# A change to a kernel

A Trainium2 kernel in raw Bass. Each change is traced through the code before it is run; then its result is given, and at the end why.

## The inputs

From the reference program:

~~~python
D_MODEL = 1024
BATCH = 1
SEQ = 256
DEPTH = 2
N_EVEN = (DEPTH + 1) // 2
N_ODD = DEPTH // 2
HEAD_DIM = 64
ATT_HEADS = D_MODEL // (2 * HEAD_DIM)
ATT_WIDTH = ATT_HEADS * HEAD_DIM
ROPE_DIM = HEAD_DIM // 4
ROPE_THETA = 500000.0
DILATED_BRANCHES = ((128, 1), (512, 4), (2048, 16))
ATT_BLOCK = 128
NEG_INF = -1e30
SSM_WIDTH = D_MODEL - ATT_WIDTH
SSM_GROUP = 16
SSM_GROUPS = SSM_WIDTH // SSM_GROUP
SSM_STATE = 64
EVEN_IN = 3 * ATT_WIDTH + SSM_WIDTH
LRU_WIDTH = D_MODEL
LRU_BLOCKS = 4
LRU_BLOCK_DIM = LRU_WIDTH // LRU_BLOCKS
CONV_WIDTH = 4
RG_C = 8.0
FFN_HIDDEN = -(-8 * D_MODEL // (3 * 256)) * 256
NORM_EPS = 1e-6
GRID_W = 64
ROPE_THETA_2 = 10000.0
Q_BLOCK = 128
EPS = 1e-6
N_MIXERS = 2
N_MEM = 256
MEM_HEADS = 4
MEM_HEAD_DIM = 128
MEM_W = MEM_HEADS * MEM_HEAD_DIM
MLA_HEADS = 8
MLA_Q_RANK = 384
MLA_KV_RANK = 256
MLA_NOPE = 128
MLA_ROPE = 64
MLA_V = 128
MLA_IN_W = MLA_Q_RANK + MLA_KV_RANK + MLA_ROPE
GQA_HEADS = 8
GQA_KV_HEADS = 2
GQA_HEAD_DIM = 128
def setup_inputs(seed=0):
    out = dict(first_inputs(seed))
    for name, value in second_inputs(seed + 1).items():
        if name != "x":
            out[name + "_2"] = value
    return out
def setup_inputs(seed=0):
    import zlib
    import numpy as np
    out = dict(_drawn_inputs(seed))
    spreads = {}
    factors = {'s5_a_re': 8.0,
     'rg_conv_b': 2.902,
     'rg_b_r': 8.0,
     'rg_b_i': 8.0,
     'mem_norm_2': 8.0,
     'norm_mix_2': 6.133,
     'memq_norm_2': 8.0,
     'memk_norm_2': 8.0,
     'mla_q_a_norm_2': 8.0,
     'mla_kv_a_norm_2': 8.0,
     'mla_q_norm_2': 8.0,
     'mla_k_norm_2': 8.0,
     'gqa_q_norm_2': 8.0,
     'gqa_k_norm_2': 8.0}
    for name, (base, spread) in spreads.items():
        noise = np.random.default_rng([zlib.crc32(name.encode()), seed]).standard_normal(out[name].shape)
        drawn = base * np.exp(spread * noise) if base else spread * noise
        out[name] = __import__('jax').numpy.asarray(drawn.astype(out[name].dtype))
    for name, factor in factors.items():
        out[name] = (out[name] * factor).astype(out[name].dtype)
    return out
~~~

## The kernel

This version passes the check below. Parts that the changes do not touch are left out, as marked.

~~~python
import numpy as np
import concourse.bass as bass
from concourse import mybir
from collections import namedtuple
from contextlib import ExitStack
F = 2816
CH = 2048
NR = 3
NW = 3
EV_OUT = (0, 2, 4, 6)
def cut(name, lead, k0, nk, cols):
    return ("mat", name, lead, k0, nk, tuple(cols))
# ... lines 13 to 63 left out
def pack(inputs, order):
    out = np.zeros((len(order), 128, CH), np.float32)
    for n, pieces in enumerate(order):
        at = 0
# ... lines 68 to 98 left out
        elif name in ("s5_a_re", "s5_a_im"):
# ... lines 100 to 122 left out
def rope_tables(dim):
    row = np.repeat(np.arange(4, dtype=np.float32), 64)
# ... lines 125 to 127 left out
    cs, sn = [], []
# ... lines 129 to 155 left out
class Tally:
    def __init__(self):
        self.n = 0
    def up(self):
        self.n += 1
# ... lines 161 to 167 stand in the diff
    lama lamd zo zt xg conv cph cpl gt tg odth odaa b4 b1 b2 b3 b8 b9 b10
    mt mhi mlo msq qpr kz vm z nz gturn gout ct cth ctl gq kv kpp kpt qpp qpt"""
Signals = namedtuple("Signals", SIGNALS)
NAMED_RSTD = """row0 p10 p11 row1 p20 p21 row2 mem0 memk0 p30 p31 row3 p40 p41 row4
    zq zk mem1 zm pe memk1 qp n0 nk0 n1 nk1 row5 row6 g3 g2 g0 g1 row7"""
RSTD = numbered(NAMED_RSTD)
HSQ = counted(("memk0", 8), ("zq", 2), ("zk", 2), ("zm", 8), ("pe", 2), ("memk1", 8), ("qp", 2), ("n0", 8), ("nk0", 8),
              ("n1", 8), ("nk1", 8), ("g3", 8), ("g2", 4), ("g0", 8), ("g1", 8))
NZ = counted(*((n, 2) for n in "memk0 zq zk zm kp memk1 qp n0 nk0 n1 nk1 g3 g2 g0 g1".split()))
ZEV = counted(*((n, 2) for n in "za zb zc z2 z0 zk0 vt0 z1 zk1 vt1 g3 g2 g0 g1".split()))
GT = counted(("memk0", 2), ("qmt", 2), ("memk1", 2), ("qt0", 2), ("kt0", 2), ("qt1", 2), ("kt1", 2),
             ("g3", 2), ("g2", 1), ("g0", 2), ("g1", 2))
SO = dict(memk0=8, zq=20, zk=22, zm=26, pe=24, memk1=8, qp=42, n0=34, nk0=8, n1=34, nk1=8, g3=26, g2=20, g0=8, g1=34)
def program(nc, A, PLAN, NCH):
    f32, f32r, i32 = mybir.dt.float32, mybir.dt.float32r, mybir.dt.int32
    ALU, ACT, AX = mybir.AluOpType, mybir.ActivationFunctionType, mybir.AxisListType
    MUL, ADD, SUB = ALU.mult, ALU.add, ALU.subtract
# ... lines 185 to 190 left out
    with top:
        S = Signals(*[top.enter_context(nc.semaphore("s_" + n)) for n in SIGNALS.split()])
# ... lines 193 to 195 left out
        X = sb("X", [128, 2, 1024])
        HTh, HTl = sb("HTh", [128, 8, 256], f32r), sb("HTl", [128, 8, 256], f32r)
# ... lines 198 to 205 left out
        RAW = sb("RAW", [128, NR, CH])
        WH, WL = sb("WH", [128, NW, CH], f32r), sb("WL", [128, NW, CH], f32r)
# ... lines 208 to 210 left out
        st = sb("st", [128, 64])
        mh = sb("mh", [128, 16])
        YG = sb("YG", [128, 2, 1024])
        JK = sb("JK", [128, 1024])
        PS = top.enter_context(nc.psum_tensor("PS", [128, 8, 512], f32))
# ... lines 216 to 267 left out
        with ExitStack() as sc:
# ... lines 269 to 271 left out
            XC = sb("XC", [128, 8, 256])
# ... lines 273 to 276 left out
            HS, MN = XC, YG
            scope.pop()
        FB[1] = ffn_buffers("ffn1")
        with ExitStack() as sc:
# ... lines 281 to 287 left out
            ZA, ZB, ZC, ZD = (sb(f"Z{i}", [128, 2, 512]) for i in range(4))
# ... lines 289 to 314 left out
        WHEN = (3, 5, 5, 5, 5, 3, 3, 3)
# ... lines 316 to 320 left out
        def turn_n(ed, t, j):
            return 4 * ed + 2 * t + j + 1
        def htlo_n(ed, t, k):
            return 16 * ed + 8 * t + k + 1
# ... lines 325 to 328 left out
        HEADS2 = [dict(parts=[(QMT[:, h, :], KM[:, 0, h, :])], v=[VM[:, 0, kt, 128 * h:128 * h + 128] for kt in range(2)],
                       banks=(4, 5), at=128 * h) for h in range(4)]
        HEADS2 += [dict(parts=[(QTn[:, h, :], KTn[:, h, :]), (QTp[:, h, :], KPT[:, :])],
                        v=[VV[:, kt, 128 * h:128 * h + 128] for kt in range(2)],
                        banks=((6, 7), (4, 5))[h // 4], at=128 * (h % 4)) for h in range(8)]
        HEADS3 = [dict(parts=[(QMg[:, h, :], KM[:, 1, h, :])], v=[VM[:, 1, kt, 128 * h:128 * h + 128] for kt in range(2)],
                       banks=(4, 5), at=128 * h) for h in range(4)]
        HEADS3 += [dict(parts=[(QTg[:, h, :], KTg[:, h // 4, :])],
                        v=[Zg[2][:, kt, 256 + 128 * (h // 4):384 + 128 * (h // 4)] for kt in range(2)],
                        banks=((6, 7), (4, 5))[h // 4], at=128 * (h % 4)) for h in range(8)]
        def pe(e):
# ... lines 340 to 343 left out
            def transp(out, src):
                p = src.shape[0]
                return e.transpose(out, src, ident[0:p, 0:p])
            def product(c, out, src, k, t, w, start, stop):
                hi, lo = src
                ts = slice(128 * t, 128 * t + 128)
                return mm3(out, hi[:, k, ts], lo[:, k, ts], WH[:, c % NW, w], WL[:, c % NW, w], start, stop)
            def four(b, src, jp, before=None):
                for j in range(2):
                    for t in range(2):
                        if before:
                            before(j, t)
# ... lines 356 to 363 stand in the diff
                        k = 4 * j + i
# ... lines 365 to 386 stand in the diff
                k = 0
                for ci, c in enumerate(cs):
                    e.wait_ge(S.lo, c + 4)
                    last = min(k + per, nkt) - 1
                    while k <= last:
                        for t in range(2):
                            if before:
                                before(k, t)
                            w = slice(off + (k % per) * N, off + (k % per + 1) * N)
                            tk = product(c, PS[:, banks[t], 0:N], src, k, t, w, k == 0, k == nkt - 1)
                        if k == last:
                            tk.then_inc(keep or S.used, 1)
                        for fn in at[k] if at and k in at else ():
                            fn()
                        k += 1
                    if hook:
# ... lines 403 to 411 stand in the diff
                for ci, c in enumerate(cs[:-2]):
                    e.wait_ge(S.lo, c + 4)
                    before(ci)
                    for t in range(2):
                        for k in (2 * ci, 2 * ci + 1):
                            tk = both(c, k, t)
                    tk.then_inc(S.used, 1)
                    if ci == 0 and behind:
                        behind()
                for t in range(2):
                    for i in range(4):
                        c = cs[n - 2 + i // 2]
# ... lines 424 to 438 stand in the diff
                def fold(g):
                    b = 4 + g % 2
# ... lines 441 to 455 left out
                wide_mm(cs[22:], ed + 1, lambda k: ydst(f, k), lambda ci: e.wait_ge(S.ylo, fold_n(f, ci)), lambda: fold(10))
# ... lines 457 to 658 left out
            rows_mm(PLAN["ev_k"], 4, 8, 512, HT, (0, 1), k_free,
                    at={0: [lambda: b_u(1)], 1: [direct_terms], 3: [lambda: c_h(0)], 5: [lambda: b_u(2)]})
            rows_mm(PLAN["ev_v"], 4, 8, 512, HT, (2, 3), v_free,
                    at={0: [lambda: c_h(1), lambda: b_u(3)], 3: [q_turn], 5: [lambda: c_h(2)], 6: [k_turn]})
# ... lines 663 to 714 left out
            wide_mm(PLAN["od_out"], 3, lambda k: (YAh, YAl, k), lambda ci: e.wait_ge(S.b10, ci + 1),
                    free0=lambda: e.wait_ge(S.vm, 2))
            gain_turn(KZ, "memk0", (6, 7))
            ffn(1, 3, lambda: e.wait_ge(S.gout, GT["memk0"] + 2))
            def c_turn(ks, b):
                for i, k in enumerate(ks):
                    for t in range(2):
# ... lines 722 to 725 left out
                        src = ZA[:, t, 128 * k:128 * k + 128] if k < 3 else ZB[:, t, 128 * (k - 3):128 * (k - 3) + 128]
# ... lines 727 to 821 left out
            gain_turn(Zg[2], "g2", (2, 3), tiles=2)
            def fill3(h):
                if h == 0:
                    rows_mm(PLAN["gqa1"], 4, 8, 512, HT, (6, 7), evacuated("g0"))
                elif h == 3:
                    gain_turn(Zg[0], "g0", (2, 3), lambda jp: e.wait_ge(S.ptd, 12 + 3 - jp))
                elif h == 4:
                    gain_turn(Zg[1], "g1", (2, 3), lambda jp: e.wait_ge(S.ptd, 12 + 4) if jp else e.wait_ge(S.gout, GT["g0"] + 1))
            def ready3(h):
                if h == 0:
                    e.wait_ge(S.gout, GT["g3"] + 2)
                elif h == 4:
                    e.wait_ge(S.gout, GT["g0"] + 2)
                elif h == 8:
                    e.wait_ge(S.gout, GT["g1"] + 2)
            def tfree3(h):
                if h == 0:
                    e.wait_ge(S.gout, GT["g2"] + 1)
                elif h == 1:
                    e.wait_ge(S.z, ZEV["g2"] + 2)
                elif h == 3:
                    e.wait_ge(S.gout, GT["g0"] + 2)
                elif h == 4:
                    e.wait_ge(S.gout, GT["g1"] + 2)
            def pvfree3(h):
                if h == 4:
                    e.wait_ge(S.z, ZEV["g1"] + 2)
            attention(20, HEADS3, P3, PT3, Y3, ready3, fill3, tfree3, pvfree3)
            wide_mm(PLAN["out1"], 7, lambda k: (YAh, YAl, k), lambda ci: e.wait_ge(S.ol, 11 + ci) if ci < 4 else None)
            ffn(3, 7)
        def act(e):
# ... lines 853 to 865 stand in the diff
            GAINS = (("norm_mix_pre", 0), ("norm_ffn_pre", 0), ("norm_mix_pre", 8), ("norm_ffn_pre", 8),
                     ("norm_mix_2", 0), ("norm_ffn_2", 0), ("norm_mix_2", 8), ("norm_ffn_2", 8))
            def turn(ed, t, then=None):
                name, gi = GAINS[ed]
                ts = slice(128 * t, 128 * t + 128)
                for j in range(2):
                    e.wait_ge(S.turn, turn_n(ed, t, j))
                    for i in range(4):
                        k = 4 * j + i
                        tk = copy(HTh[:, k, ts], PS[:, 4 + 2 * t + j, 128 * i:128 * i + 128], col(name, gi + k))
# ... lines 876 to 894 stand in the diff
                row_squares(ed)
                feed(cs[0])
# ... lines 897 to 902 left out
            def wide_mm(cs, ed, behind=None, after=()):
                post = 1 <= ed <= 4
                for ci, c in enumerate(cs[:-2]):
                    if ci == 0 and behind:
                        behind()
                    feed(c)
                    if ci < len(after):
                        after[ci]()
# ... lines 911 to 922 stand in the diff
                def tanh(g):
                    p = FPAIRS[g % 3]
                    e.wait_ge(S.used, cs[2 * g + 1] + 1)
                    if g == 0:
                        e.wait_ge(S.rsx, f + 1)
                    for t in range(2):
                        if g > 1:
                            e.wait_ge(S.sg, gt_n(f, g - 2, t))
                        e.activation(TH[:, g % 2, t, :], PS[:, p[t], 0:256], ACT.Tanh, scale=st[:, 4 + t:5 + t]).then_inc(S.th, 1)
# ... lines 932 to 942 left out
                wide_mm(cs[22:], ed + 1, lambda: fold(10))
            def head_squares(name, zs, nh, d):
# ... lines 945 to 958 stand in the diff
            def gain_turn(name, dst, gain, bks, tiles=4):
                for jp in range(tiles // 2):
                    e.wait_ge(S.gturn, GT[name] + jp + 1)
                    copy(dst(2 * jp), pair(bks[jp]), gain).then_inc(S.gout, 1)
            def mem_hi(i):
                for j in range(4):
                    e.wait_ge(S.mt, 4 * i + j + 1)
                    for k in (2 * j, 2 * j + 1):
                        tk = copy(HTh[:, k, :], PS[:, 4 + j, 256 * (k % 2):256 * (k % 2) + 256], col("mem_norm_2", k))
                    tk.then_inc(S.mhi, 1)
            def mem_squares(i):
# ... lines 970 to 976 stand in the diff
            def mem_v(i, bks):
                for t in range(2):
                    copy(VM[:, i, t, :], PS[:, bks[t], :], st[:, 16 + t:17 + t]).then_inc(S.vm, 1)
# ... lines 980 to 982 left out
            e.wait_ge(S.fills, 1)
            copy(st[:, 62:64], mh[:, 0:2])
# ... lines 985 to 995 left out
            def angles(q):
# ... lines 997 to 1005 left out
                if q == 0:
                    e.wait_ge(S.fills, 3)
# ... lines 1008 to 1082 left out
            def attention0():
                for h in range(10):
                    if h < 8:
                        for t in range(2):
# ... lines 1087 to 1090 left out
                            e.activation(P0[:, h % 2, t, 0:n], SM0[:, h % 2, t, 0:n], ACT.Exp, bias=M0[:, h, t:t + 1], scale=-1.0,
                                         accum_out=den0[:, t, h:h + 1]).then_inc(S.ex, 1)
                    if 0 <= h - 1 < 8:
                        dst, src = PT0[:, (h - 1) % 2, :, :].rearrange("p t k -> p (t k)"), PS[:, 2 + (h - 1) % 2, :]
# ... lines 1095 to 1202 left out
            def mem_norm():
# ... lines 1204 to 1282 left out
            def attention(base, heads, P, M, den, fill):
                def scores(h):
# ... lines 1285 to 1287 left out
                    for t in range(2):
                        e.activation(P[:, h % 2, t, :], PS[:, h % 2, 256 * t:256 * t + 256], ACT.Exp, bias=M[:, h, t:t + 1],
                                     accum_out=den[:, t, h:h + 1]).then_inc(S.ex, 1)
# ... lines 1291 to 1327 left out
            e.wait_ge(S.hsq, HSQ["g3"] + 8)
# ... lines 1329 to 1333 left out
            e.wait_ge(S.hsq, HSQ["g2"] + 4)
            head_norm("g0", two(Zg[0]), 4, 128, "g0")
            def fill3(h):
# ... lines 1337 to 1339 left out
                elif h == 1:
                    feed(PLAN["gqa1"][1])
                    e.wait_ge(S.hsq, HSQ["g0"] + 8)
                    head_norm("g1", two(Zg[1]), 4, 128, "g1")
                elif h == 3:
                    gain_turn("g0", lambda j: QTg[:, j:j + 2, :], gqg[:, 1:2], (2, 3))
                elif h == 4:
                    gain_turn("g1", lambda j: QTg[:, 4 + j:6 + j, :], gqg[:, 1:2], (2, 3))
            attention(20, HEADS3, P3, M3, den3, fill3)
            wide_mm(PLAN["out1"], 7)
            ffn(3, 7)
            for t in range(2):
                e.wait_ge(S.x, x_n(8, t, 1))
                e.dma_start(A["out"][128 * t:128 * t + 128, 512:1024], X[:, t, 512:1024]).then_inc(S.c_o1, 16)
            e.wait_ge(S.c_o1, 32)
        def dve(e):
            n_split = [1]
# ... lines 1357 to 1367 stand in the diff
                    return e.tensor_tensor(out, src, hi.bitcast(f32), SUB)
                return e.scalar_tensor_tensor(out, src, gain, hi.bitcast(f32), MUL, SUB)
            GAINS = (("norm_mix_pre", 0), ("norm_ffn_pre", 0), ("norm_mix_pre", 8), ("norm_ffn_pre", 8),
                     ("norm_mix_2", 0), ("norm_ffn_2", 0), ("norm_mix_2", 8), ("norm_ffn_2", 8))
            def turn(ed, t, then=None):
                name, gi = GAINS[ed]
                ts = slice(128 * t, 128 * t + 128)
                for j in range(2):
                    e.wait_ge(S.hthi, turn_n(ed, t, j))
                    for i in range(4):
                        k = 4 * j + i
# ... lines 1379 to 1410 stand in the diff
                    feed(c)
                    if hook:
                        hook(ci)
            def wide_mm(cs, ed, behind=None, after=()):
                for ci, c in enumerate(cs[:-2]):
                    if ci == 0 and behind:
                        behind()
                    feed(c)
                    if ci < len(after):
# ... lines 1420 to 1429 stand in the diff
            def ffn(f, ed):
                cs = PLAN[FFNS[f]]
                TH, SG, AN = FB[f][2:]
                def gate(g):
                    p = FPAIRS[g % 3]
                    for t in range(2):
                        e.wait_ge(S.th, gt_n(f, g, t))
                        e.scalar_tensor_tensor(SG[:, g % 2, t, :], TH[:, g % 2, t, :], 1.0, PS[:, p[t], 0:256], ADD, MUL).then_inc(S.sg, 1)
# ... lines 1438 to 1447 left out
                e.wait_ge(S.rs, RSTD[f"row{ed}"])
                e.tensor_tensor(st[:, 6:8], st[:, 2:4], st[:, 2:4], MUL)
                e.tensor_scalar(st[:, 4:6], st[:, 2:4], 0.5, None, MUL).then_inc(S.rsx, 1)
# ... lines 1451 to 1456 left out
                wide_mm(cs[22:], ed + 1, lambda: fold(10))
            def mem_lo(i):
                for j in range(4):
# ... lines 1460 to 1472 stand in the diff
                    zv = z.rearrange("p (h d) -> p h d", d=d)
                    r = st[:, SO[name] + nh * n:SO[name] + nh * n + nh]
                    e.tensor_tensor(zv, zv, r.unsqueeze(2).to_broadcast([128, nh, d]), MUL).then_inc(S.nz, 1)
            def reduce_2pi(x, n):
                k = pd.n
                e.tensor_scalar(n, x, 1.0 / TWO_PI, MAGIC, MUL, ADD).then_inc(S.pd, pd.up())
                e.wait_ge(S.pd, pd.n)
                e.tensor_scalar(n, n, MAGIC, None, SUB).then_inc(S.pd, pd.up())
                for cc in (C1, C2, C3):
                    e.wait_ge(S.pd, pd.n)
                    e.scalar_tensor_tensor(x, n, -cc, x, MUL, ADD).then_inc(S.pd, pd.up())
# ... lines 1484 to 1506 left out
            e.wait_ge(S.pd, PD["g1"])
# ... lines 1508 to 1562 left out
            def table(q):
# ... lines 1564 to 1567 left out
                e.scalar_tensor_tensor(TN[:, :, :], Sn, MAGIC, C, SUB, SUB).then_inc(S.nr, 1)
# ... lines 1569 to 1571 left out
            def skip(q):
                two = lambda a: a.rearrange("p (t two) -> p two t", two=2)
                e.wait_ge(S.ch, q + 1)
                e.scalar_tensor_tensor(two(yq[:, q, :]), two(uT[:, q, :]), col("s5_d", q),
                                       PS[:, 7, 0:256].rearrange("p (two t) -> p two t", two=2), MUL, ADD).then_inc(S.ssm, 1)
            def rotate(q):
# ... lines 1578 to 1589 left out
                for r in range(2):
                    e.tensor_tensor(Gq[:, r, :, :], Gq[:, r, :, :], T2[:, 1 - r, :, :], SUB).then_inc(S.dv, dv.up())
                rotated[q] = dv.n
            def scan(q):
# ... lines 1594 to 1597 left out
                for r in range(2):
                    e.tensor_tensor_scan(flat(Gq[:, r, :, :]), flat(RT[:, 4 * q:4 * q + 4, :]), flat(Gq[:, r, :, :]), 0.0, MUL, ADD).then_inc(S.dv, dv.up())
                if q:
                    e.wait_ge(S.ch, q)
                e.wait_ge(S.dv, dv.n)
# ... lines 1603 to 1609 stand in the diff
            table(0)
            late_c()
# ... lines 1612 to 1643 left out
            def attention0():
# ... lines 1645 to 1654 left out
                for h in range(9):
                    step(h)
                    if h < 8:
                        for t in range(2):
# ... lines 1659 to 1663 left out
                            e.tensor_tensor_reduce(out=SM0[:, h % 2, t, 0:n], in0=PS[:, h % 2, 256 * t:256 * t + n], in1=cbias[:, t, 0:n],
                                                   scale=-1.0, scalar=3e38, op0=ADD, op1=ALU.min, accum_out=M0[:, h, t:t + 1]).then_inc(S.mx, 1)
# ... lines 1666 to 1736 left out
            e.tensor_scalar(L(3), L(2), 1.0 / 19, 1.0 / 17, MUL, ADD).then_inc(S.dv, dv.up())
            for m in (15, 13, 11, 9, 7, 5, 3, 1):
# ... lines 1739 to 1741 left out
                e.tensor_scalar(L(3), L(3), 1.0 / m, None, ADD).then_inc(S.dv, dv.up())
# ... lines 1743 to 1746 left out
            e.scalar_tensor_tensor(L(3), L(3), 2.0, L(4), MUL, ADD).then_inc(S.dv, dv.up())
# ... lines 1748 to 1766 left out
            feed(PLAN["rg1"][0])
            zeroed.append(gates_root(1))
# ... lines 1769 to 1777 stand in the diff
                for i, k in enumerate(ks):
# ... lines 1779 to 1785 stand in the diff
                    e.tensor_scalar(Z[:, t, 0:d], Z[:, t, 0:d], st[:, at:at + 1], None, MUL).then_inc(S.nz, 1)
            def rope_table(dst, tb, gr, d):
# ... lines 1788 to 1794 left out
            def rope(name, z, nh, d, t, tg, RP, RQ):
# ... lines 1796 to 1798 left out
                e.tensor_tensor(RP[:, 0:nh, :], zv, tg[:, 0, t, :].unsqueeze(1).to_broadcast([128, nh, d]), MUL).then_inc(S.dv, dv.up())
                for ax in range(2):
                    for f in range(2):
                        a, b = 2 * q * ax + q * f, 2 * q * ax + q * (1 - f)
                        e.tensor_tensor(RQ[:, 0:nh, a:a + q], zv[:, :, b:b + q],
                                        tg[:, 1, t, a:a + q].unsqueeze(1).to_broadcast([128, nh, q]), MUL).then_inc(S.dv, dv.up())
                e.wait_ge(S.dv, dv.n)
                e.tensor_tensor(zv, RP[:, 0:nh, :], RQ[:, 0:nh, :], ADD).then_inc(S.dv, dv.up())
                roped[0] = dv.n
                r = st[:, SO[name] + nh * t:SO[name] + nh * t + nh]
                e.wait_ge(S.rs, RSTD[name])
                e.wait_ge(S.dv, dv.n)
                e.tensor_tensor(zv, zv, r.unsqueeze(2).to_broadcast([128, nh, d]), MUL).then_inc(S.nz, 1)
            two = lambda Z: [Z[:, t, :] for t in range(2)]
            edge_mm(PLAN["mla_a"], 4)
            feed(PLAN["mla_a"][1])
# ... lines 1815 to 1821 stand in the diff
            table0 = dv.n
            rope_table(tg[:, 1, :, :, :], tb, GR[:, 1, :], 64)
# ... lines 1824 to 1828 left out
            feed(PLAN["mla_c"][0])
            mem_lo(1)
# ... lines 1831 to 1860 stand in the diff
            def attention(base, heads, M, den, PT, Y, fill):
                for h in range(14):
                    if h < 12:
                        e.wait_ge(S.qk, base + h + 1)
                        e.tensor_reduce(M[:, h, :], PS[:, h % 2, :].rearrange("p (t k) -> p t k", t=2), AX.X, ALU.max,
# ... lines 1866 to 1872 left out
                    if h >= 2 and (h - 2) % 4 == 3:
                        g = (h - 2) // 4
                        n0 = 2 + 2 * ((base - 8) // 4 + g)
                        bk = heads[4 * g]["banks"]
                        divide(0, slice(4 * g, 4 * g + 4), Y, den, bk, (0, 0), 512, 128, 2 * (base + 4 * g + 4), base + 4 * g + 4, n0 if g else 0)
# ... lines 1878 to 1888 stand in the diff
            attention(8, HEADS2, M2, den2, PT2, Y2, fill2)
            wide_mm(PLAN["out0"], 5)
# ... lines 1891 to 1895 left out
            e.wait_ge(S.c_gr, 32)
            for i in range(2):
# ... lines 1898 to 1913 stand in the diff
                if h == 0:
# ... lines 1915 to 1930 stand in the diff
            def mem_rows():
                for t in range(2):
                    e.dma_start(MN[:, t, :], A["mem"][128 * t:128 * t + 128, :]).then_inc(S.c_mem, 16)
            e.memset(mh[:, :], -0.5).then_inc(S.fills, 1)
            e.wait_ge(S.fills, 1)
            e.memset(hp[:, 0:1], TWO_PI / 4).then_inc(S.fills, 1)
            e.memset(hp[:, 1:2], MAGIC).then_inc(S.fills, 1)
            e.wait_ge(S.pd, PD["R2"])
            for q in range(4):
                e.tensor_copy(RT[:, 4 * q:4 * q + 4, :].rearrange("p (b h) t -> p b h t", b=2),
# ... lines 1941 to 1947 stand in the diff
            e.tensor_tensor(CFe[:, 0, :, :], CFo[:, 0, :, :], ar, MUL).then_inc(S.pp, 1)
            e.tensor_tensor(CP_[:, :, :], CFo[:, 1, :, :], ai, MUL).then_inc(S.pp, 1)
            e.wait_ge(S.pp, PP["e2"])
            e.tensor_tensor(CFe[:, 0, :, :], CFe[:, 0, :, :], CP_[:, :, :], ADD).then_inc(S.pp, 1)
# ... lines 1952 to 1954 left out
            e.tensor_tensor(CFe[:, 1, :, :], CFe[:, 1, :, :], CQ_[:, :, :], SUB).then_inc(S.pp, 1)
            ropes = Tally()
            e.wait_ge(S.pa, PA["rope"])
            for n, Z in enumerate((Qn, Kn)):
                for t in range(2):
# ... lines 1960 to 1970 left out
                    e.tensor_tensor(zv[:, :, 0:8], RA[:, :, 0:8], RB[:, :, 8:16], SUB).then_inc(S.ropes, ropes.up())
                    e.wait_ge(S.ropes, ropes.n)
                    tk = e.tensor_tensor(zv[:, :, 8:16], RA[:, :, 8:16], RB[:, :, 0:8], ADD)
                    if t:
                        tk.then_inc(S.rope, 1)
                    else:
# ... lines 1977 to 2025 stand in the diff
                    e.wait_ge(S.lo, c + 1)
                e.dma_start(RAW[:, c % NR, :], A["w"][c]).then_inc((S.w0, S.w1, S.w2)[c % NR], 16)
            e.dma_start(X[:, 0, :], A["x"][0:128, :]).then_inc(S.c_x0, 16)
            e.dma_start(ident[:, :], A["tab"][:, 0:128]).then_inc(S.c_id, 16)
            e.dma_start(RAW[:, 0, 0:512], A["w"][0, :, 0:512]).then_inc(S.w0a, 16)
            e.dma_start(RAW[:, 0, 512:1024], A["w"][0, :, 512:1024]).then_inc(S.w0b, 16)
            e.dma_start(RAW[:, 0, 1024:1536], A["w"][0, :, 1024:1536]).then_inc(S.w0c, 16)
            e.dma_start(RAW[:, 0, 1536:2048], A["w"][0, :, 1536:2048]).then_inc(S.w0d, 16)
            weights(1)
            e.dma_start(X[:, 1, :], A["x"][128:256, :]).then_inc(S.c_x1, 16)
# ... lines 2036 to 2043 left out
            for t in range(2):
                e.wait_ge(S.x, x_n(8, t, 0))
                e.dma_start(A["out"][128 * t:128 * t + 128, 0:512], X[:, t, 0:512]).then_inc(S.c_o0, 16)
# ... lines 2047 to 2067 left out
    PLAN, order = plan()
# ... lines 2069 to 2088 left out
~~~

## The check

Each version is built for the chip and then run in the instruction-level simulator with its race detector on. The run must end, and the outputs must be finite and agree with the reference within bounds. A version can fail by a data race, a semaphore race, a deadlock, NaN or inf, wrong values, a read of memory that it has not written, or a refusal by the build. The simulator fills memory that was never written with NaN and refuses most reads of bytes that still belong to an earlier tile. The race detector takes semaphore waits and drains, with what follows from them, as order. Queue order serves between TensorE's matmuls and transposes, except in the row-tile case below; on another engine it does not order a compute instruction's write after an earlier compute instruction's read, whatever the distance. It also counts as data races, when nothing orders them, two engines on one PSUM bank and 32-partition quadrant, reads included; two matmuls from different row tiles of one tiling mode into one bank and quadrant; and two Pool instructions in which different Q7 cores both read or both write the same 16 partitions, the cores being counted from each operand's start partition. A wait on an engine's compute instruction covers its earlier compute instructions. Most reads of SBUF or PSUM bytes last written under another tensor's name are refused, padding included.

## Change 1, to the kernel above

~~~diff
--- before.py
+++ after.py
@@ -161,7 +161,7 @@
         return 1
 SIGNALS = """w0 w1 w2 hi lo used
     c_c c_id c_x0 c_x1 c_p c_i c_t c_B c_C c_m c_S c_bc c_tb c_gr c_mem c_o0 c_o1
-    fills half turn hthi htlo x yg sq ssum var rs rowsq hsq
+    fills half turn hthi htlo x yg sq var rs hi2 rowsq hsq
     rsx th sg an fold yhi ylo
     w0a w0b w0c w0d pa pd pp rt rtz dv ev pairs uq rope ropes bhalf bu ang sab trig nr bread bet bbe k0p k0 ch w ssm gy gh gl
     qk mx ex tp pta ptd pv yt ytp oh ol glua glud
@@ -356,8 +356,8 @@
                         o = j * 256 + t * 128
                         tk = transp(PS[:, b, o:o + 128], src[:, t, 128 * (2 * jp + j):128 * (2 * jp + j) + 128])
                 return tk
-            def turn(ed, t):
-                for j in range(2):
+            def turn(ed, t, halves=(0, 1)):
+                for j in halves:
                     if ed:
                         e.wait_ge(S.x, x_n(ed, t, j))
                     for i in range(4):
@@ -365,22 +365,31 @@
                         tk = transp(PS[:, 4 + 2 * t + j, 128 * i:128 * i + 128], X[:, t, 128 * k:128 * k + 128])
                     tk.then_inc(S.turn, 1)
             def edge_mm(cs, per, N, banks, ed, free1=None):
+                def edge_product(c, t, k, w):
+                    ts = slice(128 * t, 128 * t + 128)
+                    out = PS[:, banks[t], 0:N]
+                    if k % 4 == 0:
+                        e.wait_ge(S.hthi, turn_n(ed, t, k // 4))
+                    e.matmul(out, HTh[:, k, ts], WH[:, c % NW, w], start=k == 0, stop=False)
+                    e.matmul(out, HTh[:, k, ts], WL[:, c % NW, w], start=False, stop=False)
+                    e.wait_ge(S.htlo, htlo_n(ed, t, k))
+                    return e.matmul(out, HTl[:, k, ts], WH[:, c % NW, w], start=False, stop=k == 7)
                 for k in range(8):
                     c, w = cs[k // per], slice((k % per) * N, (k % per + 1) * N)
                     if c == 0:
                         e.wait_ge(S.lo, k + 1)
                     elif k % per == 0:
                         e.wait_ge(S.lo, c + 4)
-                    e.wait_ge(S.htlo, htlo_n(ed, 0, k))
-                    product(c, PS[:, banks[0], 0:N], (HTh, HTl), k, 0, w, k == 0, k == 7)
+                    edge_product(c, 0, k, w)
                     if k == WHEN[ed]:
                         if free1:
                             free1()
-                        turn(ed, 1)
+                        turn(ed, 1, (0,))
+                    elif k == WHEN[ed] + 1:
+                        turn(ed, 1, (1,))
                 for k in range(8):
                     c, w = cs[k // per], slice((k % per) * N, (k % per + 1) * N)
-                    e.wait_ge(S.htlo, htlo_n(ed, 1, k))
-                    tk = product(c, PS[:, banks[1], 0:N], (HTh, HTl), k, 1, w, k == 0, k == 7)
+                    tk = edge_product(c, 1, k, w)
                     if k % per == per - 1:
                         tk.then_inc(S.used, 1)
             def rows_mm(cs, per, nkt, N, src, banks, before=None, hook=None, off=0, keep=None, at=None):
@@ -403,9 +412,15 @@
                         hook(ci)
             def wide_mm(cs, ed, src_of, before, behind=None, free0=None):
                 n = len(cs)
-                def both(c, k, t):
+                def next_turn():
+                    if free0:
+                        free0()
+                    turn(ed, 0)
+                def both(c, k, t, between=None):
                     hi, lo, j = src_of(k)
                     for half in range(2):
+                        if half and between:
+                            between()
                         o = (k % 2) * 1024 + half * 512
                         tk = product(c, PS[:, 2 * t + half, :], (hi, lo), j, t, slice(o, o + 512), k == 0, k == 2 * n - 1)
                     return tk
@@ -424,15 +439,11 @@
                         if t == 0 and i % 2 == 0:
                             e.wait_ge(S.lo, c + 4)
                             before(n - 2 + i // 2)
-                        tk = both(c, 2 * n - 4 + i, t)
+                        tk = both(c, 2 * n - 4 + i, t, next_turn if t == 1 and i == 3 and ed < 8 else None)
                         if t == 0 and i == 3:
                             tk.then_inc(S.half, 1)
                         if t == 1 and i % 2:
                             tk.then_inc(S.used, 1)
-                if ed < 8:
-                    if free0:
-                        free0()
-                    turn(ed, 0)
             def ffn(f, ed, free1=None):
                 cs = PLAN[FFNS[f]]
                 AN = FB[f][4]
@@ -853,13 +864,17 @@
             n_split = [1]
             def split_hi(c, w=slice(0, CH)):
                 e.activation(WH[:, c % NW, w], RAW[:, c % NR, w], ACT.Copy).then_inc(S.hi, 1)
-            def feed(c):
+            def feed(c, ed=0):
                 while n_split[0] <= min(c + NW, NCH - 1):
                     n = n_split[0]
                     e.wait_ge((S.w0, S.w1, S.w2)[n % NR], 16 * ((n - 1) // NR + 1))
                     if n >= NW:
                         e.wait_ge(S.used, n - NW + 1)
-                    split_hi(n)
+                    if ed:
+                        e.activation(WH[:, n % NW, 0:1024], RAW[:, n % NR, 0:1024], ACT.Copy).then_inc(S.hi2, 1)
+                        split_hi(n, slice(1024, CH))
+                    else:
+                        split_hi(n)
                     n_split[0] = n + 1
             def copy(out, src, scale=1.0):
                 return e.activation(out, src, ACT.Copy, scale=scale)
@@ -876,19 +891,19 @@
                     tk.then_inc(S.hthi, 1)
                     if then:
                         then(j)
+            def squares(out, src, n, total):
+                return e.activation(out, src, ACT.Square, scale=n ** -0.5, accum_out=total)
             def row_squares(ed):
                 for t in range(2):
                     if t:
                         e.wait_ge(S.rowsq, 2 * ed + 1)
-                    e.activation(JK[:, :], X[:, t, :], ACT.Square, accum_out=st[:, 2 + t:3 + t]).then_inc(S.rowsq, 1)
+                    squares(JK[:, :], X[:, t, :], 1024, st[:, 2 + t:3 + t]).then_inc(S.rowsq, 1)
             def post_squares(ed, t):
                 if ed == 3 and t == 0:
                     e.wait_ge(S.hsq, HSQ["memk0"] + 8)
-                for hf in range(2):
-                    if t:
-                        e.wait_ge(S.sq, 4 * (ed - 1) + hf + 1)
-                    e.activation(JK[:, 512 * hf:512 * hf + 512], PS[:, 2 * t + hf, :], ACT.Square,
-                                 accum_out=st[:, 60 + 2 * t + hf:61 + 2 * t + hf]).then_inc(S.sq, 1)
+                if t:
+                    e.wait_ge(S.sq, 2 * (ed - 1) + 1)
+                squares(JK[:, :].rearrange("p (a b) -> p a b", a=2), PS[:, 2 * t:2 * t + 2, :], 1024, st[:, t:t + 1]).then_inc(S.sq, 1)
             def edge_mm(cs, ed):
                 turn(ed, 1)
                 feed(cs[0] - 1)
@@ -911,12 +926,13 @@
                 if post:
                     e.wait_ge(S.half, ed)
                     post_squares(ed, 0)
-                feed(cs[-2])
+                feed(cs[-2], ed if ed < 8 else 0)
+                def second(j):
+                    if post and j == 0:
+                        e.wait_ge(S.used, cs[-1] + 1)
+                        post_squares(ed, 1)
                 if ed < 8:
-                    turn(ed, 0)
-                if post:
-                    e.wait_ge(S.used, cs[-1] + 1)
-                    post_squares(ed, 1)
+                    turn(ed, 0, second)
             def ffn(f, ed):
                 cs = PLAN[FFNS[f]]
                 TH = FB[f][2]
@@ -945,14 +961,14 @@
                 n0 = HSQ[name]
                 if nh > 4:
                     for n, z in enumerate(zs):
-                        e.activation(JK[:, 512 * n:512 * n + nh * d], z, ACT.Square).then_inc(S.hsq, 1)
+                        e.activation(JK[:, 512 * n:512 * n + nh * d], z, ACT.Square, scale=d ** -0.5).then_inc(S.hsq, 1)
                     return
                 for n, z in enumerate(zs):
                     if n:
                         e.wait_ge(S.hsq, n0 + nh * n)
                     for i in range(nh):
-                        e.activation(JK[:, d * i:d * i + d], z[:, d * i:d * i + d], ACT.Square,
-                                     accum_out=st[:, SO[name] + nh * n + i:SO[name] + nh * n + i + 1]).then_inc(S.hsq, 1)
+                        at = SO[name] + nh * n + i
+                        squares(JK[:, d * i:d * i + d], z[:, d * i:d * i + d], d, st[:, at:at + 1]).then_inc(S.hsq, 1)
             def evac(banks, dst, sem, n=512, scaled=True):
                 for t in range(2):
                     copy(dst[:, t, 0:n], PS[:, banks[t], 0:n], st[:, 2 + t:3 + t] if scaled else 1.0).then_inc(sem, 1)
@@ -970,7 +986,7 @@
                 for t in range(2):
                     if t:
                         e.wait_ge(S.msq, 2 * i + 1)
-                    e.activation(JK[:, :], MN[:, t, :], ACT.Square, accum_out=st[:, 16 + t:17 + t]).then_inc(S.msq, 1)
+                    squares(JK[:, :], MN[:, t, :], 1024, st[:, 16 + t:17 + t]).then_inc(S.msq, 1)
             def mem_k(i, bks, kz):
                 for t in range(2):
                     copy(kz[:, t, :], PS[:, bks[t], :], st[:, 16 + t:17 + t]).then_inc(S.kz, 1)
@@ -1357,11 +1373,14 @@
             dv = Tally()
             def split_lo(c, w=slice(0, CH)):
                 e.tensor_tensor(WL[:, c % NW, w], RAW[:, c % NR, w], WH[:, c % NW, w].bitcast(f32), SUB).then_inc(S.lo, 1)
-            def feed(c):
+            def feed(c, ed=0):
                 while n_split[0] <= min(c + NW, NCH - 1):
                     n = n_split[0]
+                    if ed:
+                        e.wait_ge(S.hi2, ed)
+                        e.tensor_tensor(WL[:, n % NW, 0:1024], RAW[:, n % NR, 0:1024], WH[:, n % NW, 0:1024].bitcast(f32), SUB)
                     e.wait_ge(S.hi, n + 4)
-                    split_lo(n)
+                    split_lo(n, slice(1024, CH) if ed else slice(0, CH))
                     n_split[0] = n + 1
             def rest(out, src, hi, gain=None):
                 if gain is None:
@@ -1379,32 +1398,24 @@
                         rest(HTl[:, k, ts], PS[:, 4 + 2 * t + j, 128 * i:128 * i + 128], HTh[:, k, ts], col(name, gi + k)).then_inc(S.htlo, 1)
                     if then:
                         then(j)
-            def variance(name, out, ss, n):
-                e.tensor_scalar(out, ss, 1.0 / n, 1e-6, MUL, ADD).then_inc(S.var, 1)
-            def row_var(ed):
-                e.wait_ge(S.rowsq, 2 * ed + 2)
-                variance(f"row{ed}", st[:, 2:4], st[:, 2:4], 1024)
             def add(ed, t):
-                if not 1 <= ed <= 4:
-                    for hf in range(2):
-                        x = X[:, t, 512 * hf:512 * hf + 512]
-                        e.tensor_tensor(x, PS[:, 2 * t + hf, :], x, ADD).then_inc(S.x, 1)
-                    return
+                for hf in range(2):
+                    x = X[:, t, 512 * hf:512 * hf + 512]
+                    e.tensor_tensor(x, PS[:, 2 * t + hf, :], x, ADD).then_inc(S.x, 1)
+            def post_gain(ed, t):
+                e.wait_ge(S.sq, 2 * (ed - 1) + t + 1)
                 for hf in range(2):
                     cs = slice(512 * hf, 512 * hf + 512)
-                    e.wait_ge(S.sq, 4 * (ed - 1) + 2 * t + hf + 1)
                     e.tensor_tensor(YG[:, t, cs], PS[:, 2 * t + hf, :], BC[:, cs], MUL).then_inc(S.yg, 1)
-                e.tensor_tensor(st[:, t:t + 1], st[:, 60 + 2 * t:61 + 2 * t], st[:, 61 + 2 * t:62 + 2 * t], ADD).then_inc(S.ssum, 1)
-                e.wait_ge(S.ssum, 2 * (ed - 1) + t + 1)
-                variance(f"p{ed}{t}", st[:, t:t + 1], st[:, t:t + 1], 1024)
+            def post_add(ed, t):
                 e.wait_ge(S.rs, RSTD[f"p{ed}{t}"])
                 for hf in range(2):
                     x = X[:, t, 512 * hf:512 * hf + 512]
+                    e.wait_ge(S.yg, 4 * (ed - 1) + 2 * t + hf + 1)
                     e.scalar_tensor_tensor(x, YG[:, t, 512 * hf:512 * hf + 512], st[:, t:t + 1], x, MUL, ADD).then_inc(S.x, 1)
             def edge_mm(cs, ed):
                 turn(ed, 1)
                 feed(cs[0] - 1)
-                row_var(ed)
                 feed(cs[0])
             def rows_mm(cs, hook=None):
                 for ci, c in enumerate(cs):
@@ -1420,10 +1431,16 @@
                         after[ci]()
                 if ed <= 4:
                     e.wait_ge(S.c_bc, 16 * ed)
+                    post_gain(ed, 0)
+                    post_add(ed, 0)
+                    feed(cs[-2], ed)
+                    turn(ed, 0, lambda j: post_gain(ed, 1) if j == 0 else None)
+                    post_add(ed, 1)
+                    return
                 e.wait_ge(S.half, ed)
                 add(ed, 0)
-                feed(cs[-2])
                 if ed < 8:
+                    feed(cs[-2], ed)
                     turn(ed, 0)
                 e.wait_ge(S.used, cs[-1] + 1)
                 add(ed, 1)
@@ -1460,13 +1477,6 @@
                     e.wait_ge(S.mhi, 4 * i + j + 1)
                     for k in (2 * j, 2 * j + 1):
                         rest(HTl[:, k, :], PS[:, 4 + j, 256 * (k % 2):256 * (k % 2) + 256], HTh[:, k, :], col("mem_norm_2", k)).then_inc(S.mlo, 1)
-            def mem_var(i):
-                e.wait_ge(S.msq, 2 * i + 2)
-                variance(f"mem{i}", st[:, 16:18], st[:, 16:18], 1024)
-            def head_var(name, nh, d):
-                e.wait_ge(S.hsq, HSQ[name] + 2 * nh)
-                s = st[:, SO[name]:SO[name] + 2 * nh]
-                variance(name, s, s, d)
             def scaled(name, zs, nh, d):
                 e.wait_ge(S.rs, RSTD[name])
                 for n, z in enumerate(zs):
@@ -1603,7 +1613,6 @@
                 e.tensor_tensor(W[:, 0:2, :, :], Gq, cosT[:, q % 2, :, :].unsqueeze(1).to_broadcast([128, 2, 4, 128]), MUL).then_inc(S.w, 1)
                 e.tensor_tensor(W[:, 2:4, :, :], Gq, SX[:, q % 2, :, :, :], MUL).then_inc(S.w, 1)
             rotated = {}
-            row_var(0)
             feed(PLAN["ev_u"][0] - 1)
             late_b()
             feed(PLAN["ev_u"][0])
@@ -1769,9 +1778,8 @@
             rows_mm(PLAN["mem00"])
             rows_mm(PLAN["mem01"], lambda ci: gates_out(1, zeroed[1]) if ci == 0 else None)
             def mem_norm():
-                head_var("memk0", 4, 128)
                 scaled("memk0", [KZ[:, t, :] for t in range(2)], 4, 128)
-            wide_mm(PLAN["od_out"], 3, after=(lambda: mem_var(0), mem_norm))
+            wide_mm(PLAN["od_out"], 3, after=(lambda: None, mem_norm))
             ffn(1, 3)
             def c_lo(n, ks, b):
                 e.wait_ge(S.cth, n)
@@ -1779,7 +1787,6 @@
                     gain = col("mla_q_a_norm_2", k) if k < 3 else col("mla_kv_a_norm_2", k - 3)
                     rest(CTl[:, k, :], PS[:, b, 256 * i:256 * i + 256], CTh[:, k, :], gain).then_inc(S.ctl, 1)
             def c_norm(name, Z, d):
-                head_var(name, 1, d)
                 e.wait_ge(S.rs, RSTD[name])
                 for t in range(2):
                     at = SO[name] + t
@@ -1815,7 +1822,6 @@
             c_norm("zq", ZA, 384)
             feed(PLAN["mla_b"][0])
             c_norm("zk", ZB, 256)
-            mem_var(1)
             e.wait_ge(S.c_tb, 16)
             e.wait_ge(S.c_gr, 16)
             rope_table(tg[:, 0, :, :, :], tb, GR[:, 0, :], 64)
@@ -1831,30 +1837,23 @@
             feed(PLAN["mla_c"][1])
             c_lo(1, (0, 1), 2)
             c_lo(2, (2, 3), 3)
-            head_var("zm", 4, 128)
-            head_var("pe", 1, 64)
             scaled("zm", two(ZC), 4, 128)
             for t in range(2):
                 rope("pe", ZA[:, t, 384:448], 1, 64, t, tg[:, 1, :, :, :], RP, RQ)
             feed(PLAN["mem10"][0])
             c_lo(3, (4,), 4)
             feed(PLAN["mem10"][1])
-            head_var("memk1", 4, 128)
             feed(PLAN["qb2"][0])
             for n in range(2):
                 e.wait_ge(S.hsq, HSQ["qp"] + n + 1)
                 e.tensor_reduce(st[:, 42 + 8 * n:50 + 8 * n], JK[:, 512 * n:512 * n + 512].rearrange("p (h d) -> p h d", d=64),
                                 AX.X, ADD).then_inc(S.qpr, 1)
-            e.wait_ge(S.qpr, 2)
-            variance("qp", st[:, 42:58], st[:, 42:58], 64)
             scaled("memk1", two(ZD), 4, 128)
             for t in range(2):
                 rope("qp", ZB[:, t, :], 8, 64, t, tg[:, 0, :, :, :], RP, RQ)
             feed(PLAN["mem11"][0])
             feed(PLAN["mem11"][1])
             feed(PLAN["qb0"][0])
-            head_var("n0", 4, 128)
-            head_var("nk0", 4, 128)
             scaled("n0", two(ZA), 4, 128)
             scaled("nk0", two(ZC), 4, 128)
             feed(PLAN["kvb0"][0])
@@ -1878,11 +1877,8 @@
                         for jp in range(2):
                             attn_lo(n0 + jp + 1, bk[jp], (8, 0, 4)[g] + 2 * jp)
             def fill2(h):
-                if h == 1:
-                    head_var("n1", 4, 128)
-                elif h == 2:
+                if h == 2:
                     scaled("n1", two(ZB), 4, 128)
-                    head_var("nk1", 4, 128)
                 elif h == 3:
                     feed(PLAN["kvb1"][0])
                     scaled("nk1", two(ZD), 4, 128)
@@ -1898,16 +1894,13 @@
                 rope_table(tgg[:, i, :, :, :], tbg, GRg[:, i, :], 128)
             roped[0] = dv.n
             feed(PLAN["gqa3"][1])
-            head_var("g3", 4, 128)
             scaled("g3", two(Zg[3]), 4, 128)
             feed(PLAN["gqa2"][0])
             feed(PLAN["gqa2"][1])
-            head_var("g2", 2, 128)
             for t in range(2):
                 rope("g2", Zg[2][:, t, 0:256], 2, 128, t, tgg[:, 1, :, :, :], RPg, RQg)
             feed(PLAN["gqa0"][0])
             feed(PLAN["gqa0"][1])
-            head_var("g0", 4, 128)
             for t in range(2):
                 rope("g0", Zg[0][:, t, :], 4, 128, t, tgg[:, 0, :, :, :], RPg, RQg)
             def fill3(h):
@@ -1915,16 +1908,31 @@
                     feed(PLAN["gqa1"][0])
                 elif h == 1:
                     feed(PLAN["gqa1"][1])
-                    head_var("g1", 4, 128)
                 elif h in (2, 3):
                     rope("g1", Zg[1][:, h - 2, :], 4, 128, h - 2, tgg[:, 0, :, :, :], RPg, RQg)
             attention(20, HEADS3, M3, den3, PT3, Y3, fill3)
             wide_mm(PLAN["out1"], 7)
             ffn(3, 7)
         def pool(e):
-            def power(name, at, n=1):
+            def rsqrt(name, at, n):
+                e.tensor_scalar(st[:, at:at + n], st[:, at:at + n], 1e-6, None, ADD).then_inc(S.var, 1)
                 e.wait_ge(S.var, RSTD[name])
                 e.tensor_tensor(st[:, at:at + n], st[:, at:at + n], mh[:, 0:n], ALU.pow).then_inc(S.rs, 1)
+            def row_rsqrt(ed):
+                e.wait_ge(S.rowsq, 2 * ed + 2)
+                rsqrt(f"row{ed}", 2, 2)
+            def post_rsqrt(ed, t):
+                e.wait_ge(S.sq, 2 * (ed - 1) + t + 1)
+                rsqrt(f"p{ed}{t}", t, 1)
+            def mem_rsqrt(i):
+                e.wait_ge(S.msq, 2 * i + 2)
+                rsqrt(f"mem{i}", 16, 2)
+            def head_rsqrt(name, n):
+                if name == "qp":
+                    e.wait_ge(S.qpr, 2)
+                else:
+                    e.wait_ge(S.hsq, HSQ[name] + n)
+                rsqrt(name, SO[name], n)
             def gain_row(i, ed):
                 e.wait_ge(S.x, x_n(ed, 1, 1))
                 e.dma_start(BC[:, :], A["rows"][:, 1024 * i:1024 * i + 1024]).then_inc(S.c_bc, 16)
@@ -1941,7 +1949,7 @@
                               R2[:, 4 * q:4 * q + 4].rearrange("p (h b) -> p b h", h=2).unsqueeze(3).to_broadcast([128, 2, 2, 128])).then_inc(S.rt, 1)
             e.wait_ge(S.rt, 4)
             e.memset(RT[:, :, 0:1], 0.0).then_inc(S.rtz, 1)
-            power("row0", 2, 2)
+            row_rsqrt(0)
             e.wait_ge(S.pd, PD["CF"])
             wide16 = lambda a: a.unsqueeze(2).to_broadcast([128, 16, 32])
             ar, ai = wide16(ARE), wide16(SN)
@@ -1977,49 +1985,49 @@
                         tk.then_inc(S.ropes, ropes.up())
             e.wait_ge(S.k0p, 1)
             e.dma_start(BC[:, :], A["rows"][:, 0:1024]).then_inc(S.c_bc, 16)
-            power("p10", 0)
-            power("p11", 1)
+            post_rsqrt(1, 0)
+            post_rsqrt(1, 1)
             gain_row(2, 1)
-            power("row1", 2, 2)
-            power("p20", 0)
-            power("p21", 1)
+            row_rsqrt(1)
+            post_rsqrt(2, 0)
+            post_rsqrt(2, 1)
             gain_row(1, 2)
             mem_rows()
-            power("row2", 2, 2)
-            power("mem0", 16, 2)
-            power("memk0", SO["memk0"], 8)
-            power("p30", 0)
-            power("p31", 1)
+            row_rsqrt(2)
+            mem_rsqrt(0)
+            head_rsqrt("memk0", 8)
+            post_rsqrt(3, 0)
+            post_rsqrt(3, 1)
             gain_row(3, 3)
-            power("row3", 2, 2)
-            power("p40", 0)
-            power("p41", 1)
+            row_rsqrt(3)
+            post_rsqrt(4, 0)
+            post_rsqrt(4, 1)
             e.wait_ge(S.x, x_n(4, 1, 1))
             e.dma_start(tb[:, :, :, :], A["tab2"][:, 0:256].rearrange("p (c t d) -> p c t d", c=2, t=2)).then_inc(S.c_tb, 16)
             e.dma_start(GR[:, :, :], A["rows"][:, 4096:4224].rearrange("p (a d) -> p a d", a=2)).then_inc(S.c_gr, 16)
             mem_rows()
-            power("row4", 2, 2)
-            power("zq", SO["zq"], 2)
-            power("zk", SO["zk"], 2)
-            power("mem1", 16, 2)
-            power("zm", SO["zm"], 8)
-            power("pe", SO["pe"], 2)
-            power("memk1", SO["memk1"], 8)
-            power("qp", SO["qp"], 16)
-            power("n0", SO["n0"], 8)
-            power("nk0", SO["nk0"], 8)
-            power("n1", SO["n1"], 8)
-            power("nk1", SO["nk1"], 8)
-            power("row5", 2, 2)
+            row_rsqrt(4)
+            head_rsqrt("zq", 2)
+            head_rsqrt("zk", 2)
+            mem_rsqrt(1)
+            head_rsqrt("zm", 8)
+            head_rsqrt("pe", 2)
+            head_rsqrt("memk1", 8)
+            head_rsqrt("qp", 16)
+            head_rsqrt("n0", 8)
+            head_rsqrt("nk0", 8)
+            head_rsqrt("n1", 8)
+            head_rsqrt("nk1", 8)
+            row_rsqrt(5)
             e.wait_ge(S.x, x_n(6, 1, 1))
             e.dma_start(tbg[:, :, :, :], A["tab2"][:, 256:768].rearrange("p (c t d) -> p c t d", c=2, t=2)).then_inc(S.c_tb, 16)
             e.dma_start(GRg[:, :, :], A["rows"][:, 4224:4480].rearrange("p (a d) -> p a d", a=2)).then_inc(S.c_gr, 16)
-            power("row6", 2, 2)
-            power("g3", SO["g3"], 8)
-            power("g2", SO["g2"], 4)
-            power("g0", SO["g0"], 8)
-            power("g1", SO["g1"], 8)
-            power("row7", 2, 2)
+            row_rsqrt(6)
+            head_rsqrt("g3", 8)
+            head_rsqrt("g2", 4)
+            head_rsqrt("g0", 8)
+            head_rsqrt("g1", 8)
+            row_rsqrt(7)
         def sync(e):
             def weights(c):
                 if c >= NR:
~~~

### Trace

1. Inventory, in diff order.
- SIGNALS: drops `ssum`, adds `hi2`.
- PE `turn`: gains `halves`. PE `edge_mm`: own three matmuls with separate `hthi` and `htlo` waits; the t=1 turn is split over k=WHEN and WHEN+1.
- PE `wide_mm`: `turn(ed, 0)` (banks 4, 5) moves between the two halves of the last t=1 product.
- ACT `feed`: half-chunk split with `hi2`. Squares carry scale `n ** -0.5`. `post_squares` covers two banks into `st[:, t]`, one `sq` per t.
- ACT `wide_mm`: `post_squares(ed, 1)` goes inside the turn.
- DVE: `feed` in halves; `variance`, `row_var`, `mem_var` and `head_var` deleted; `add` divided into `post_gain` and `post_add`.
- Pool: `power` becomes `rsqrt` (add eps, wait `var`, pow) with waits on `rowsq`, `sq`, `msq`, `hsq`, `qpr`.

2. Does `hi2` count correctly? `feed(cs[-2], ed)` follows `feed(cs[-3])`, so exactly one chunk, n = cs[-2]+3, is left, and `hi2` reaches ed once per edge, 1 to 7. ACT waits `S.used` >= cs[-2]+1 first. PE raises that at t=1, i=1, before `next_turn`. DVE's first half has no increment, but its second half increments `lo`, and a wait on an instruction covers earlier ones of that engine. It closes. For ed=8 DVE no longer feeds; `cs[:-2]` ended with c=NCH-3, whose limit is already NCH-1, so nothing is lost.

3. Can the moved PE turn deadlock at a post edge, ed=1? DVE: `post_gain(1,0)` waits `sq`>=1, which ACT gives after `half`>=1. Pool's `post_rsqrt(1,0)` waits the same and raises `rs`; `post_add` then raises x for t=0. PE transposes both halves, finishes the last product and raises `used`. ACT copied j=0, raised `hthi`, and in `second(0)` waits `used`, then writes `sq`=2. DVE after j=0 waits `sq`>=2. No edge of this chain runs backward, so it is live.

4. PSUM: ACT squares banks 0 and 1 before `sq`, and DVE reads them only after it; the same holds for 2 and 3. PE overwrites bank 0 only after x of t=0, later on DVE than `post_gain`. The transposes go to banks 4 and 5 while the open group is in bank 3, so `start` bits do not mix.

5. Does the early turn overwrite an operand of the last half product? ACT's turn for t=0 writes tokens 0:128; the remaining product takes `ts` 128:256. Disjoint even if a source lay in HTh.

6. `edge_product`, ed=1: k=0..5 for t=0, turn half 0, k=6, turn half 1, k=7. `hthi` >= turn_n(1,0,0)=5 for k=0, 6 for k=4; `htlo` 17..24. With WHEN=3 the halves come at 3 and 4. `start` stands only on the first matmul of k=0, `stop` on the last of k=7. Fine.

7. Arithmetic: Square of in·n^-0.5, summed, is the mean; Pool adds 1e-6 and takes the power -0.5. For `qp` the scaled squares are reduced by DVE with `qpr`, also a mean. `var` and `rs` each rise once per name in Pool order, and that order equals NAMED_RSTD from row0 to row7. `st[:, t]` is rewritten by ACT only after turns that depend on the previous edge's x, so the earlier scalar reads are finished.

8. Waits lost with the deletions on DVE. `head_var` held `e.wait_ge(S.hsq, HSQ[name] + 2 * nh)`. For `scaled` and `c_norm` the first action is `e.wait_ge(S.rs, RSTD[name])`; Pool raises that after the same `hsq` value, so those stay ordered. `qp` keeps its own `hsq` waits before the reduce.

9. What of `rope`? Its printed order is: multiply `zv` into RP, multiply into RQ, wait `dv`, then `e.tensor_tensor(zv, RP[...], RQ[...], ADD)`, and only afterwards `e.wait_ge(S.rs, RSTD[name])`. So the in-place rewrite of z precedes the rs wait. Before the change `head_var("pe", 1, 64)` made DVE wait until ACT's squares had read z.

10. Run `pe`. ACT squares `ZA[:, t, 384:448]`, counted in HSQ after `("zm", 8)`. DVE now runs `scaled("zm", ...)`, whose rs wait depends on HSQ["zm"]+8 only, then the rope of `pe`. The `dv` waits are DVE's own; the preceding `c_lo(1)` and `c_lo(2)` come before `scaled`. Nothing printed makes the first write of `zv` (t=0) wait for HSQ["pe"]+1 or +2. ACT's read and DVE's write of the same 64 columns are unordered. The read of z itself is safe, because rs of `zq` follows the evacuation of ZA if that evacuation precedes those squares.

11. Could the omitted lines at the head of `rope` (1796 to 1798) hold the wait? They must supply `q` and `zv`, and presumably use `roped[0]` to protect RP and RQ. They are not printed; the deleted `head_var` is the only printed wait that did this job.

12. `g2` may be worse. After `scaled("g3")`, DVE does `feed(gqa2[0])`, `feed(gqa2[1])` and `rope("g2", Zg[2]...)`. The feed waits on `hi` for chunk gqa2[1]+3; whether ACT raises that before or after evacuating gqa2 rests on left-out lines. Only `head_var("g2", 2, 128)` tied DVE to ACT's writing of Zg[2], as far as the printed lines show; whether the multiply may now read it beforehand rests on left-out lines. `g0` has the same shape, and `g1` in `fill3(2)` depends on whatever attention waits happen to cover.

13. Weighing: deadlock, counts, arithmetic and PSUM use hold. The fault met first is the unordered pair at `pe`: ACT's square read against DVE's rope write. `g2` and `g0` follow as reads against evacuations, unless left-out lines order them. Stale or unwritten bytes there would come later in the run than the first race. The forecast is a data race, with the unprinted head of `rope` as the remaining doubt.

Verdict before the run: it fails with a data race (chance of passing: 13 in 100).

### Result

The version failed with a data race.

~~~text
RaceCondition: Single-core race (core 0)
WRITE(Z0) without proper synchronization with prior op READ(Z0) which is Activation instruction #498, but this WRITE is only synchronized with Activation instructions through #497.
Prior Instruction I-1657 : ACT Activation wait:S[s_z]>=2 out=[dt.float32@JK_set:[[1024, 128], [1, 64]], dt.float32@st_set+24:[[64, 128], [1, 1]]] in=[dt.float32@Z0_set+384:[[1024, 128], [1, 64]], 0, 0.125, 0] func=ActivationFunctionType.Square  update:S[s_hsq]++1
Current Instruction I-3563 : DVE TensorTensor wait:S[s_dv]>=106 out=[dt.float32@Z0_set+384:[[1024, 128], [1, 64]]] in=[dt.float32@BC_set:[[1024, 128], [1, 64]], dt.float32@BC_set+512:[[1024, 128], [1, 64]]] op=AluOpType.add  update:S[s_dv]++1
~~~

## Trying a fix

Step 10 found it: Activation #498, Square on Z0 from column 384, raises `s_hsq`; DVE I-3563, `rope`'s ADD there, waits only `s_dv` 106. The `HSQ["pe"] + 2` wait went with `head_var`; `g2`, `g0` and `g1` lost theirs alike. Four waits restore it.

~~~diff
--- before.py
+++ after.py
@@ -1839,4 +1839,5 @@
             c_lo(2, (2, 3), 3)
             scaled("zm", two(ZC), 4, 128)
+            e.wait_ge(S.hsq, HSQ["pe"] + 2)
             for t in range(2):
                 rope("pe", ZA[:, t, 384:448], 1, 64, t, tg[:, 1, :, :, :], RP, RQ)
@@ -1898,8 +1899,10 @@
             feed(PLAN["gqa2"][0])
             feed(PLAN["gqa2"][1])
+            e.wait_ge(S.hsq, HSQ["g2"] + 4)
             for t in range(2):
                 rope("g2", Zg[2][:, t, 0:256], 2, 128, t, tgg[:, 1, :, :, :], RPg, RQg)
             feed(PLAN["gqa0"][0])
             feed(PLAN["gqa0"][1])
+            e.wait_ge(S.hsq, HSQ["g0"] + 8)
             for t in range(2):
                 rope("g0", Zg[0][:, t, :], 4, 128, t, tgg[:, 0, :, :, :], RPg, RQg)
@@ -1909,4 +1912,5 @@
                 elif h == 1:
                     feed(PLAN["gqa1"][1])
+                    e.wait_ge(S.hsq, HSQ["g1"] + 8)
                 elif h in (2, 3):
                     rope("g1", Zg[1][:, h - 2, :], 4, 128, h - 2, tgg[:, 0, :, :, :], RPg, RQg)
~~~

The four waits stand where `head_var` waited or just after it, with the old counts 2, 4, 8 and 8, so both the squares' reads and the evacuations before them precede `rope`. ACT's squares need nothing from the rope that follows, so no deadlock is expected. The other names wait on `S.rs`, behind the same squares. What remains is a later race that this one hid, perhaps over reused `st` or `JK` columns in left-out lines. Chance of passing: 84 in 100.

The patched version passed the check.

The run confirms that the four waits together clear the detector (the patched version was not run on a chip). The patch is a cure; the hunks for `g2`, `g0` and `g1` were not tested alone, and whether each is needed rests partly on left-out lines. It gives up overlap of the rope's multiplies with ACT's squares, two reads. In the forecast, "The other names wait on `S.rs`" is false of `qp`: its rope is covered by `e.wait_ge(S.hsq, HSQ["qp"] + n + 1)`.

## Why change 1 failed

Engines run independently, as the big-picture page of the Trainium skill has it, so an in-place write needs a wait that covers the other engine's earlier read. Before the change the count wait in `head_var` gave that cover. A chip has the same hazard: a late square would sum values already rewritten by the rope. How often timing would expose it is not run.

The trace in hindsight. The forecast was right, and by the real cause. Steps 9 and 10 decided it.

Step 11's doubt is settled: the left-out head of `rope` holds no wait covering that square.

Step 12's "Only `head_var("g2", 2, 128)` tied DVE to ACT's writing of Zg[2]" stays unsettled, and with it step 13's "`g2` and `g0` follow as reads against evacuations". Both rest on left-out lines, and the one failing run reported only the earlier fault at `pe`. In the printed lines the add against the squares is open for `g2` and `g0` as it was for `pe`. The patched version's waits, +4 and +8, cover both kinds, since they stand before the multiplies as well as the add.

To carry over. When a deleted helper carried a semaphore wait, check every later access that relied on it, in-place writes and reads alike, not only the consumers of the computed value. A replacement wait placed after that write does not protect the other engine's read.
